# A change to a kernel

A Trainium2 kernel in raw Bass. Each change is traced through the code before it is run; then its result is given, and at the end why.

## The inputs

From the reference program:

~~~python
D_MODEL = 1024
BATCH = 1
SEQ = 256
DEPTH = 1
GLA_HEADS = 4
GLA_DK = 64
GLA_DV = 128
GLA_GATE_RANK = 16
GLA_GATE_TEMP = 16.0
GLA_CHUNK = 64
SWA_HEADS = 8
SWA_KV_HEADS = 2
SWA_HEAD_DIM = 64
SWA_WINDOW = 128
SWA_BLOCK = 128
PEER_HEADS = 8
PEER_N_KEYS = 128
PEER_N_EXPERTS = PEER_N_KEYS * PEER_N_KEYS
PEER_QUERY_DIM = 256
PEER_TOPK = 16
PEER_TOKEN_BLOCK = 128
RMS_EPS = 1e-6
GLA_QK_WIDTH = GLA_HEADS * GLA_DK
GLA_WIDTH = GLA_HEADS * GLA_DV
SWA_WIDTH = SWA_HEADS * SWA_HEAD_DIM
SWA_KV_WIDTH = SWA_KV_HEADS * SWA_HEAD_DIM
MIX_WIDTH = GLA_WIDTH + SWA_WIDTH
IN_WIDTH = 2 * GLA_QK_WIDTH + GLA_WIDTH + GLA_GATE_RANK + GLA_WIDTH + SWA_WIDTH + 2 * SWA_KV_WIDTH
DEPTH_2 = 2
N_HEADS = 8
HEAD_DIM = D_MODEL // N_HEADS
Q_LORA = 256
KV_LORA = 128
IDX_HEADS = 8
IDX_DIM = 64
IDX_TOPK_MAX = 256
N_KV_GROUPS = 2
HEADS_PER_GROUP = N_HEADS // N_KV_GROUPS
CMP_LEN = 32
CMP_STRIDE = 16
CMP_HID = 256
SLC_BLK = 64
N_SLC_MAX = 16
WIN = 512
D_FF = 4 * D_MODEL
Q_BLK = 128
def setup_inputs(seed=0):
    out = dict(first_inputs(seed))
    for name, value in second_inputs(seed + 1).items():
        if name != "x":
            out[name + "_2"] = value
    return out
def setup_inputs(seed=0):
    import zlib
    import numpy as np
    out = dict(_drawn_inputs(seed))
    spreads = {}
    factors = {'norm2_g': 3.291,
     'b_gla_alpha': 2.944,
     'gla_norm_g': 3.818,
     'swa_norm_g': 3.269,
     'g_attn_2': 2.708,
     'g_mlp_2': 15.709,
     'a_g_q_lat_2': 3.11,
     'a_g_kv_lat_2': 8.0,
     'a_g_k_idx_2': 3.164,
     'g_kv_shared_2': 200.0,
     'cmp_pos_k_2': 28.37,
     'g_final_2': 175.449,
     'cmp_pos_v_2': 64.0}
    for name, (base, spread) in spreads.items():
        noise = np.random.default_rng([zlib.crc32(name.encode()), seed]).standard_normal(out[name].shape)
        drawn = base * np.exp(spread * noise) if base else spread * noise
        out[name] = __import__('jax').numpy.asarray(drawn.astype(out[name].dtype))
    for name, factor in factors.items():
        out[name] = (out[name] * factor).astype(out[name].dtype)
    return out
~~~

## The kernel

This version passes the check below. Parts that the changes do not touch are left out, as marked.

~~~python
from contextlib import ExitStack
import concourse.bass as bass
from concourse import mybir
ALU = mybir.AluOpType
ACT = mybir.ActivationFunctionType
F32 = mybir.dt.float32
BF16 = mybir.dt.bfloat16
F32R = mybir.dt.float32r
U32 = mybir.dt.uint32
I32 = mybir.dt.int32
AX = mybir.AxisListType.X
P = 128
T = 256
TT = T // P
D = 1024
C = D // P
# ... lines 17 to 25 left out
PH, NKEY, TOPK = 8, 128, 16
NH, HD = 8, 128
IH, IDIM, ITOP = 8, 64, 64
QL = 256
NB = 32
CL, CS, NCMP = 32, 16, 15
HID = 256
# ... lines 33 to 39 stand in the diff
    SLOT[_name] = _n
    _n += _k
NSLOT = _n
MOD = 6 * C
ARING = 4
GATED_FROM = 40
GROUPS = T // 4
_USES = [("w_in", 18), ("w_out", 8), ("peer_q", 16), ("peer_u", 128), ("a_in", 4), ("q_idx", 2), ("a_o", 8),
         ("mlp0", 32), ("kv", 12), ("b_in", 8), ("b_o", 8), ("mlp1", 32)]
USE, _n = {}, 0
for _name, _k in _USES:
    USE[_name] = _n
# ... lines 52 to 66 left out
BODY = 8
_COLS = [("b_ada", 48), ("n1", 8), ("n2", 8), ("b_alpha", 2), ("gla_g", 4), ("swa_g", 4), ("fin", 8),
         ("attn", 16), ("mlp", 16), ("q_lat", 2), ("kv_lat", 1), ("k_idx", 1), ("kv_sh", 8), ("fin2", 8),
         ("pos_k", 32), ("pos_v", 32)]
COL, _n = {}, 0
for _name, _k in _COLS:
    COL[_name] = _n
    _n += _k
# ... lines 75 to 81 stand in the diff
    units += [("nsa", tt, h, b, b == 0, b == 1) for tt in range(TT) for h in range(NH) for b in range(2)]
    return units
UNITS = attention_units()
SPAN = {k: (min(i for i, u in enumerate(UNITS) if u[0] == k), 1 + max(i for i, u in enumerate(UNITS) if u[0] == k))
        for k in ("swa", "dsa", "nsa")}
OUTNO = []
for _u in UNITS:
    OUTNO.append((OUTNO[-1] if OUTNO else -1) + (1 if _u[4] else 0))
SEMS = """c_loaded x_loaded cols_loaded small_loaded xn_ready h_scaled h_chunks h2_sq h2_sum h2_scaled h2_hi h2_lo consts_made casts_made c_silu ada_used chain_dve chain_act chain_pool slots_used evacs alr_psum
alr_copied z_psum squares sums roots normed la_parts ex_ready ex_done gla_ops kl_psum kl_copied gla_scores
# ... lines 92 to 98 stand in the diff
cmp_t_copied out_ready out_stored""".split()
def build(nc, xT_d, c_d, cols_d, ada_d, weights_d, small_d, alpha_d, keys_d, relb_d, onehot_d, sinks_d, out_d):
    ctx = ExitStack()
    with ctx:
# ... lines 103 to 122 left out
        XT = sb("XT", [P, C, T])
        Xh, Xl = sb("Xh", [P, C, T], F32R), sb("Xl", [P, C, T], F32R)
        scr = sb("scr", [P, 2 * D])
        sq = sb("sq", [P, C, T])
        R = sb("R", [P, 3 * T])
        tk = sb("tk", [P, 2304])
        ones = sb("ones", [P, P])
# ... lines 130 to 132 left out
        cols = sb("cols", [P, NCOL])
        mod = sb("mod", [P, 48])
        gain = sb("gain", [P, 2 * C])
        eps = sb("eps", [P, 1])
        stats = sb("stats", [P, 16])
# ... lines 138 to 202 left out
        qT, oT = area("back", NH, T), area("back", NH, T)
        small = area("back", C, 32)
        cq, ckv, ki = area("back", 2, T), area("back", T), area("back", T)
        qi, qa = area("back", 4, T), area("back", NH, T)
        ckvT = area("back", TT, P)
# ... lines 208 to 212 left out
        HS = area("back", C, T)
# ... lines 214 to 227 left out
        HTb = area("back", C, T)
        act_h, act_l = area_r("act_h", 4, T), area_r("act_l", 4, T)
        pacc = ctx.enter_context(nc.psum_tensor("pacc", [P, C, T], F32))
        paccf = pacc[:, :, :].rearrange("p a b -> p (a b)")
        pu = ctx.enter_context(nc.psum_tensor("pu", [P, 2, 512], F32))
        pm = ctx.enter_context(nc.psum_tensor("pm", [P, 512], F32))
        pn = ctx.enter_context(nc.psum_tensor("pn", [P, 512], F32))
        iota_ps = paccf[:, 3 * 512:3 * 512 + P]
        row_dram = nc.dram_tensor("bias_row", (NH, P, BROW), F32, kind="Internal").ap()
        def slot(n):
            return ring[:, n % RING, :]
        def column(name, i=0):
            return cols[:, COL[name] + i:COL[name] + i + 1]
        def strided(view, dims):
            a = view.ap
            return bass.AP(tensor=view.tensor, offset=view.offset, ap=[list(a[0])] + [list(d) for d in dims])
# ... lines 244 to 246 left out
        def score_psum(u):
            return (pm[:, 0:T], pn[:, 0:T], pu[:, 0, 0:T], pu[:, 1, 0:T])[u % 4]
# ... lines 249 to 251 left out
        for wide in (scr, tk, early_h, early_l, kp.rearrange("p a b -> p (a b)")):
            first_rows += [wide[:, k * D:(k + 1) * D] for k in range(2)]
        first_rows += [rs.rearrange("p a b -> p (a b)"), vg.rearrange("p a b c -> p (a b c)")]
        def mod_row(n):
            return first_rows[n] if n < 2 * C else aring[:, n % ARING, :]
        def row_bank(h):
            return paccf[:, h % 2 * 512:(h % 2 + 1) * 512]
        def entry(e):
# ... lines 260 to 265 stand in the diff
            return paccf[:, (512, 1536)[u % 2]:(512, 1536)[u % 2] + T]
        def out_psum(w, rows):
            return paccf[rows, (1024, 0)[w % 2]:(1024, 0)[w % 2] + P]
        def keys_of(u):
# ... lines 270 to 272 left out
        halves = (slice(0, 512), slice(512, D))
        def split_high(act, name, k, g=None):
            n = SLOT[name] + k
            act.wait_ge(slot_full[n % RING], tick(g, BODY // RING * 16, 16 * (n // RING + 1)))
            act.wait_ge(s["slots_used"], tick(g, BODY, n - 1))
            for half in halves:
                nc.scalar.activation(ring_hi[:, n % 2, half], ring[:, n % RING, half], ACT.Copy).then_inc(s["split_hi"], 1)
# ... lines 280 to 287 left out
        def _(sp):
            for dst, src, sem in ((cols[:, :], cols_d, "cols_loaded"), (relb[0:NB, :], relb_d, "small_loaded"),
# ... lines 290 to 297 left out
            with sp.Fori(1, NSLOT // RING) as g:
                for k in range(RING):
                    sp.wait_ge(s["slots_used"], g * RING + (k + 1 - RING))
# ... lines 301 to 303 left out
            sp.dma_start(out_d, sq[:, :, :].rearrange("p a b -> p (a b)")).then_inc(s["out_stored"], 16)
            sp.wait_ge(s["out_stored"], 16)
        @block.gpsimd
        def _(pool):
            n = [0]
            def step(ins):
                n[0] += 1
                ins.then_inc(s["chain_pool"], 1)
                pool.wait_ge(s["chain_pool"], n[0])
# ... lines 313 to 340 left out
            nc.gpsimd.memset(big[:, mid_hi:NKEY, :], 1.0).then_inc(s["ones_set"], 1)
# ... lines 342 to 350 left out
            pool.wait_ge(s["slots_used"], SLOT["peer_q"])
            for i in range(2 * PH):
                split_low(pool, nc.gpsimd, "peer_q", i)
            with pool.Fori(0, NKEY // BODY) as g:
                for k in range(BODY):
                    split_low(pool, nc.gpsimd, "peer_u", k, g)
            pool.wait_ge(s["x_ready"], 2)
            pool.wait_ge(s["row_stored"], 16)
            for h in range(NH):
# ... lines 360 to 365 stand in the diff
                                         pattern=[[P, TT], [-CS, 16]], channel_multiplier=1))
            step(nc.gpsimd.affine_select(out=blk, in_=blk, compare_op=ALU.is_ge, fill=0.0, base=0,
                                         pattern=[[-16, NH]], channel_multiplier=1))
            step(nc.gpsimd.affine_select(out=blk, in_=blk, compare_op=ALU.is_ge, fill=0.0, base=15,
# ... lines 370 to 392 left out
        def _(pe):
            mm = nc.tensor.matmul
            def wait_slot(n):
                pe.wait_ge(slot_full[n % RING], 16 * (n // RING + 1))
            def project(n, e, rhs):
                wait_slot(n)
                if e >= 2:
                    pe.wait_ge(s["evacs"], e - 1)
                for c in range(C):
                    last = mm(entry(e), slot(n)[:, c * P:(c + 1) * P], rhs[:, c, :],
                              start=(c == 0), stop=(c == C - 1))
                last.then_inc(s["slots_used"], 1)
            def project_tokens(n, e, lhs):
                wait_slot(n)
                pe.wait_ge(s["evacs"], e - 1)
# ... lines 408 to 411 left out
                last.then_inc(s["slots_used"], 1)
            def norm_sum(k, chunks=C):
                pe.wait_ge(s["squares"], SQUARED[k])
                for c in range(chunks):
                    last = mm(pn[:, 0:T], ones[:, :], sq[:, c, :], start=(c == 0), stop=(c == chunks - 1))
                last.then_inc(s["sums"], 1)
# ... lines 418 to 459 left out
            def token_slot(name, k, xh, xl, g):
                n = SLOT[name] + k
                for half, w in enumerate(halves):
                    split_ready(name, k, half, g)
                    for tt in range(TT):
                        out = paccf[:, tt * D + half * 512:tt * D + (half + 1) * 512]
                        rows = slice(tt * P, (tt + 1) * P)
# ... lines 467 to 478 left out
            def attend(kind, query, keys, values, extra=None):
# ... lines 480 to 494 left out
                def products(u):
# ... lines 496 to 499 left out
                    rows, per_key = values(u)
# ... lines 501 to 542 left out
            for h in range(GH):
                for c in range(NCHUNK):
                    for i in range(NSUB):
                        rows = slice((c % 2) * 64, (c % 2) * 64 + 64)
# ... lines 547 to 558 left out
            for c in range(3):
                for h in range(GH):
                    rows = slice((c % 2) * 64, (c % 2) * 64 + 64)
# ... lines 562 to 566 left out
            for h in range(GH):
                for c in range(NCHUNK):
                    rows = slice((c % 2) * 64, (c % 2) * 64 + 64)
# ... lines 570 to 638 left out
            last.then_inc(s["lists_psum"], 1)
            with pe.Fori(GATED_FROM // BODY, (GATED_FROM + GROUPS) // BODY) as g:
                for k in range(BODY):
                    up_slot("peer_u", k, USE["peer_u"] + k, g, BODY)
                    pe.wait_ge(s["onehots"], tick(g, BODY, k - GATED_FROM + 1))
                    pe.wait_ge(s["combined"], tick(g, BODY, k - GATED_FROM + 1))
# ... lines 645 to 648 left out
                    last.then_inc(s["products"], 1)
# ... lines 650 to 652 left out
            def open_acc():
                for b in range(2 * 4):
                    last = mm(paccf[:, b * T:(b + 1) * T], zeros[:, 0:P], zeros[:, :], start=(b % 2 == 0), stop=False,
                              skip_group_check=True)
                return last
            def close_acc():
                for b in range(2 * 4):
                    last = mm(paccf[:, b * T:(b + 1) * T], zeros[:, 0:P], zeros[:, :], start=False, stop=True,
                              skip_group_check=True)
                last.then_inc(s["acc_done"], 1)
            pe.wait_ge(s["combined"], GROUPS + 2)
            pe.wait_ge(s["weighted"], GROUPS + 2)
            open_acc()
            with pe.Fori(0, NKEY // BODY) as g:
                for k in range(BODY):
                    pe.wait_ge(s["slice_lo"], g * BODY + (k + 1))
# ... lines 669 to 691 stand in the diff
                for h in range(4):
                    for r in range(2):
# ... lines 694 to 707 stand in the diff
            pe.wait_ge(s["q_copied"], 1)
            n = SLOT["uk"]
            wait_slot(n)
# ... lines 711 to 727 stand in the diff
            n = SLOT["uv"]
            wait_slot(n)
            for h in range(NH):
                last = mm(pacc[:, h, :], slot(n)[:, h * P:(h + 1) * P], oT[:, h, :], start=True, stop=True)
            last.then_inc(s["slots_used"], 1)
            for i in range(C):
                up_slot("a_o", i, USE["a_o"] + i, None, 0, "a_o" if i == 0 else None)
# ... lines 735 to 760 left out
            for kv in range(2):
                for i in range(8):
# ... lines 763 to 767 left out
                    last.then_inc(s["slots_used"], 1)
# ... lines 769 to 820 left out
        def _(act):
            n = [0]
            def step(ins):
                n[0] += 1
                ins.then_inc(s["chain_act"], 1)
                act.wait_ge(s["chain_act"], n[0])
            def f(out, in_, func, **k):
                return nc.scalar.activation(out, in_, func, **k)
            def squares(src, dst):
                f(dst, src, ACT.Square).then_inc(s["squares"], 1)
            def root(k, width=D):
                act.wait_ge(s["sums"], k)
                f(R[:, 0:T], pn[:, 0:T], ACT.Sqrt, scale=1.0 / width, bias=eps[:, 0:1]).then_inc(s["roots"], 1)
# ... lines 834 to 843 left out
            def evac(n_slot, dst, src, **k):
                act.wait_ge(s["slots_used"], n_slot + 1)
                f(dst, src, k.pop("func", ACT.Copy), **k).then_inc(s["evacs"], 1)
            def attend(kind, out_of):
# ... lines 848 to 862 left out
                def outs(u):
                    if UNITS[u][5]:
                        rows, dst = out_of(u)
# ... lines 866 to 888 left out
            for c in range(C):
                act.wait_ge(s["h_scaled"], c + 1)
                f(HTf[:, c, :], HTf[:, c, :], ACT.Identity, bias=mod[:, 2 * c + 1:2 * c + 2],
                  scale=mod[:, 2 * c:2 * c + 1]).then_inc(s["h_chunks"], 1)
# ... lines 893 to 985 left out
            def expert_tile(k, g=None):
                act.wait_ge(s["slots_used"], tick(g, BODY, SLOT["peer_u"] + k + 1))
                dst = big[:, k, :] if g is None else big[:, bass.ds(g * BODY + k, 1), :]
                f(dst, entry(USE["peer_u"] + k), ACT.Gelu).then_inc(s["evacs"], 1)
            def gated_tile(k, place, g=None):
                act.wait_ge(s["slots_used"], tick(g, BODY, SLOT["peer_u"] + k + 1))
                act.wait_ge(s["weighted"], tick(g, BODY, k - GATED_FROM + 1))
                f(place, entry(USE["peer_u"] + k), ACT.Gelu).then_inc(s["evacs"], 1)
            def value_slice(k, g=None):
                src = big[:, k, :] if g is None else big[:, bass.ds(g * BODY + k, 1), :]
                f(vh[:, k % 2, :], src, ACT.Copy).then_inc(s["slice_hi"], 1)
# ... lines 997 to 1003 left out
            f(tk[:, 1024:1280], tk[:, 1024:1280], ACT.Exp).then_inc(s["gates_exp"], 1)
            act.wait_ge(s["lists_psum"], 1)
# ... lines 1006 to 1009 left out
            last.then_inc(s["lists_copied"], 1)
# ... lines 1011 to 1014 left out
            act.wait_ge(s["combined"], GROUPS + 2)
# ... lines 1016 to 1022 left out
            act.wait_ge(s["weighted"], NKEY - GATED_FROM + 2)
            with act.Fori(0, NKEY // BODY - 1) as g:
                for k in range(BODY):
                    split_high(act, "peer_v", k + 2, g)
                    value_slice(k + 2, g)
            for k in range(NKEY - BODY, NKEY - 2):
                split_high(act, "peer_v", k + 2)
# ... lines 1030 to 1071 stand in the diff
            both_high(pacc)
            split_high(act, "a_o", 1)
            def after_product(product, name):
                for i in range(C):
                    act.wait_ge(s["evacs"], USE[product] + i + 1)
# ... lines 1077 to 1082 left out
            def mlp(name, x_no, tiles):
                root(NORM[name])
                def hidden_tile(k, g=None):
                    j, done = k % 4, (k // BODY) * 4 + k % 4
                    act.wait_ge(s["evacs"], tick(g, 4, USE[name] + done + 1))
                    f(act_t[:, j, :], relu_t[:, j, :], ACT.Square)
                    f(act_h[:, j, :], relu_t[:, j, :], ACT.Square).then_inc(s["act_hi"], 1)
# ... lines 1090 to 1110 left out
            act.wait_ge(s["slots_used"], SLOT["kv"] + 8)
            act.wait_ge(s["normed"], NORM["attn1"])
            both_high(HTb)
            for kv in range(2):
                act.wait_ge(s["slots_used"], SLOT[("w1k", "w1v")[kv]] + 8)
                f(hgelu[0:2 * NCMP, kv, :], (pm, pn)[kv][0:2 * NCMP, 0:HID], ACT.Gelu_apprx_tanh).then_inc(s["hid_gelu"], 1)
            act.wait_ge(s["hid_psum"], 1)
            f(hid.rearrange("p a b c -> p (a b) c"),
              paccf[:, 0:P].rearrange("p (a c) -> p a c", c=32)[:, :, 0:2 * NCMP], ACT.Copy).then_inc(s["hid_copied"], 1)
            act.wait_ge(s["slots_used"], SLOT["w2"] + 1)
# ... lines 1121 to 1144 left out
        def _(dve):
            v = nc.vector
            n = [0]
            def step(ins):
                n[0] += 1
                ins.then_inc(s["chain_dve"], 1)
                dve.wait_ge(s["chain_dve"], n[0])
# ... lines 1152 to 1158 left out
            def scaled(dst, src, gains, k, width=T):
                dve.wait_ge(s["roots"], k)
                step(v.reciprocal(R[:, 0:T], R[:, 0:T]))
                for c in range(len(gains)):
                    last = v.scalar_tensor_tensor(dst[:, c, :], src[:, c, :], gains[c], R[:, 0:T], ALU.mult, ALU.mult)
                return last
            def attend(kind, bias, gate=None, filler=None):
# ... lines 1166 to 1177 left out
                def normed(u):
# ... lines 1179 to 1310 left out
            v.tensor_copy(stats[:, 0:1], stats[:, 0:1]).then_inc(s["normed"], 1)
# ... lines 1312 to 1321 left out
                    v.tensor_tensor(XT[:, i, :], entry(e), XT[:, i, :], ALU.add).then_inc(s["evacs"], 1)
# ... lines 1323 to 1342 left out
                        v.tensor_tensor(XT[:, i, :], entry(e), XT[:, i, :], ALU.add).then_inc(s["evacs"], 1)
# ... lines 1344 to 1347 left out
                v.tensor_copy(stats[:, 0:1], stats[:, 0:1]).then_inc(s["x_ready"], 1)
# ... lines 1349 to 1363 left out
            v.tensor_copy(stats[:, 0:1], stats[:, 0:1]).then_inc(s["x_ready"], 1)
# ... lines 1365 to 1371 left out
            v.tensor_copy(stats[:, 0:1], stats[:, 0:1]).then_inc(s["normed"], 1)
# ... lines 1373 to 1440 left out
            def second_keys(j, g=None):
# ... lines 1442 to 1445 left out
                last.then_inc(s["onehots"], 1)
            def combine(j, g=None):
                dve.wait_ge(s["products"], tick(g, BODY, j + 1 - (GATED_FROM if g is not None else 0)))
                w = big[:, :, j * 4:j * 4 + 4] if g is None else big[:, :, bass.ds(g * 4 * BODY + (4 * j - 4 * GATED_FROM), 4)]
                dve.wait_ge(s["weighted"], tick(g, BODY, j + 2 - (GATED_FROM if g is not None else 0)))
                v.tensor_tensor(w, (pm, pn)[j % 2][:, :].rearrange("p (t e) -> p e t", t=4), w, ALU.mult)\
                    .then_inc(s["combined"], 1)
            def weigh(k, place, g=None):
                dve.wait_ge(s["evacs"], tick(g, BODY, USE["peer_u"] + k + 1))
                w = big[:, k, :] if g is None else big[:, bass.ds(g * BODY + k, 1), :].rearrange("p a b -> p (a b)")
                v.tensor_tensor(w, place, w, ALU.mult).then_inc(s["weighted"], 1)
# ... lines 1457 to 1460 left out
            v.tensor_copy(stats[:, 0:1], stats[:, 0:1]).then_inc(s["combined"], 2)
            v.tensor_copy(stats[:, 1:2], stats[:, 1:2]).then_inc(s["weighted"], 2)
            dve.wait_ge(s["ones_set"], 1)
# ... lines 1464 to 1467 left out
            with dve.Fori(GATED_FROM // BODY, (GATED_FROM + GROUPS) // BODY - 1) as g:
                for k in range(BODY):
                    combine(k, g)
                    first_keys(k + 2, g)
                    dve.wait_ge(s["combined"], tick(g, BODY, k - GATED_FROM + 3))
                    weigh(k, slab_psum(k), g)
                    second_keys(k + 2, g)
            for j in range(GROUPS - BODY, GROUPS):
# ... lines 1476 to 1478 left out
                dve.wait_ge(s["combined"], j + 3)
# ... lines 1480 to 1482 left out
            for k in range(GATED_FROM + GROUPS, NKEY):
                if k + 2 >= NKEY:
                    slice_low(k + 2 - NKEY)
                    split_low(dve, v, "peer_v", k + 2 - NKEY)
                weigh(k, slab_psum(k))
            dve.wait_ge(s["weighted"], NKEY - GATED_FROM + 2)
            with dve.Fori(0, NKEY // BODY - 1) as g:
# ... lines 1490 to 1517 stand in the diff
                L = (tt + 1) * P
                dve.wait_ge(s["rel_relu"], i + 1)
                if i % IH:
                    dve.wait_ge(s["rel_added"], i)
                    v.scalar_tensor_tensor(score[:, tt, 0:L], rel[:, i % 4, 0:L], wi[:, tt, h:h + 1], score[:, tt, 0:L],
                                           ALU.mult, ALU.add).then_inc(s["rel_added"], 1)
# ... lines 1524 to 1527 left out
            for r in range(ITOP // 8):
# ... lines 1529 to 1531 left out
                    last = v.max(top8[:, tt, :], src[:, tt, 0:L])
                step(last)
                for tt in range(TT):
                    L = (tt + 1) * P
# ... lines 1536 to 1541 stand in the diff
            step(last)
            dve.wait_ge(s["bias_ready"], 1)
            def dsa_bias(u, S, ps):
                tt, h = UNITS[u][1:3]
                L = keys_of(u)
                step(v.tensor_tensor(S, ps, Bt[:, h, T - L:T], ALU.add))
# ... lines 1548 to 1553 stand in the diff
            def mlp_out(name, k):
                inverse_root(NORM[name])
                v.tensor_copy(stats[:, 0:1], stats[:, 0:1]).then_inc(s["normed"], 1)
                def relu(k, g=None):
                    j, done = k % 4, (k // BODY) * 4 + k % 4
                    dve.wait_ge(s["slots_used"], tick(g, BODY, SLOT[name] + k + 1))
                    v.scalar_tensor_tensor(relu_t[:, j, :], entry(USE[name] + j), 0.0, R[:, 0:T], ALU.max, ALU.mult)\
                        .then_inc(s["evacs"], 1)
# ... lines 1562 to 1583 left out
            dve.wait_ge(s["acc_done"], 2)
            for c in range(C):
                v.tensor_tensor(XT[:, c, :], pacc[:, c, :], XT[:, c, :], ALU.add).then_inc(s["x_chunks"], 1)
# ... lines 1587 to 1591 left out
            def kv_out(i):
                dve.wait_ge(s["slots_used"], SLOT["kv"] + i + 1)
                if i < 8:
                    v.tensor_tensor(KV[:, KV_TILES[i], :], entry(USE["kv"] + i), R[:, 0:T], ALU.mult).then_inc(s["evacs"], 1)
                else:
                    v.tensor_copy(KV[:, KV_TILES[i], :], entry(USE["kv"] + i)).then_inc(s["evacs"], 1)
# ... lines 1598 to 1603 left out
                last = v.scalar_tensor_tensor(HTb[:, i, :], XT[:, i, :], column("attn", C + i), R[:, 0:T], ALU.mult, ALU.mult)
# ... lines 1605 to 1657 left out
            def nsa_bias(u, S, ps):
                L = keys_of(u)
                v.tensor_tensor(S, ps, Bt[:, UNITS[u][2], T - L:T], ALU.add).then_inc(s["att_biased"], 1)
# ... lines 1661 to 1667 left out
            dve.wait_ge(s["acc_done"], 3)
            v.tensor_tensor(XT[:, :, :], pacc[:, :, :], XT[:, :, :], ALU.add).then_inc(s["x_ready"], 1)
            dve.wait_ge(s["x_ready"], 4)
            scaled(sq, XT, [column("fin2", c) for c in range(C)], NORM["fin2"]).then_inc(s["out_ready"], 1)
def kernel(**inputs):
# ... lines 1673 to 1676 left out
    def tiles(w):
        return w.reshape(C, P, -1, P).transpose(2, 1, 0, 3).reshape(-1, P, D)
# ... lines 1679 to 1688 left out
    a_in = a["a_w_in_2"][0]
    kidx = a_in[:, 384:448]
    a_tiles = tiles(np.concatenate([a_in[:, :384], kidx, kidx], axis=1))
    def rows2(w):
        return w.reshape(2, P, -1, 512).transpose(2, 1, 0, 3).reshape(-1, P, D)
    def mlp(l):
        up = tiles(a["w_up_2"][l]).reshape(-1, 4, P, D)
        down = a["w_down_2"][l].reshape(-1, 4, P, D)
        return np.concatenate([up, down], axis=1).reshape(-1, P, D)
    def w1(w):
        return w.reshape(8, 4, P, HID).transpose(0, 2, 1, 3).reshape(8, P, D)
    w2 = np.concatenate([w.reshape(2, P, P).transpose(1, 0, 2).reshape(P, 256)
                         for w in (a["cmp_w2_k_2"], a["cmp_w2_v_2"])] + [np.zeros((P, 512), np.float32)], axis=1)[None]
# ... lines 1702 to 1709 stand in the diff
    small = np.concatenate([alr, a_in[:, 448:456], b_in[:, D:]], axis=1).reshape(C, P, 48).transpose(1, 0, 2)
    def cols(x):
        return x.reshape(-1, P).T
    by_chunk = [i for c in range(C) for i in (C + c, c)] + list(range(2 * C, MOD))
    k_idx_g = a["a_g_k_idx_2"][0]
    columns = np.concatenate([
        cols(a["b_ada"][0])[:, by_chunk], cols(a["norm1_g"][0]), cols(a["norm2_g"][0]), cols(a["b_gla_alpha"][0]),
# ... lines 1717 to 1740 left out
~~~

## The check

Each version is built for the chip and then run in the instruction-level simulator with its race detector on. The run must end, and the outputs must be finite and agree with the reference within bounds. A version can fail by a data race, a semaphore race, a deadlock, NaN or inf, wrong values, a read of memory that it has not written, or a refusal by the build. The simulator fills memory that was never written with NaN and refuses most reads of bytes that still belong to an earlier tile.

## Change 1, to the kernel above

~~~diff
--- before.py
+++ after.py
@@ -33,7 +33,7 @@
 FF = 4096
 BROW = 384
 _COUNTS = [("w_in", 18), ("w_out", 8), ("peer_q", 16), ("peer_u", 128),
-           ("peer_v", 128), ("a_in", 4), ("uq", 2), ("q_idx", 1), ("uk", 1), ("uv", 1), ("a_o", 8), ("mlp0", 64),
+           ("peer_v", 128), ("a_in", 4), ("q_idx", 1), ("uq", 2), ("uk", 1), ("uv", 1), ("a_o", 8), ("mlp0", 64),
            ("kv", 8), ("kv_t", 4), ("w1k", 8), ("w1v", 8), ("w2", 1), ("b_in", 8), ("b_o", 8), ("mlp1", 64)]
 SLOT, _n = {}, 0
 for _name, _k in _COUNTS:
@@ -75,7 +75,7 @@
 NCOL = _n
 NORMS = ["n1", "gla", "swa", "n2", "fin", "attn0", "lat", "mlp0", "attn1", "mlp1", "fin2"]
 NORM = {n: i + 1 for i, n in enumerate(NORMS)}
-SQUARED = {n: i + 1 for i, n in enumerate(n for n in NORMS if n not in ("mlp0", "attn1", "mlp1"))}
+SQUARED = {n: i + 1 for i, n in enumerate(n for n in NORMS if n not in ("fin", "attn0", "lat", "mlp0", "attn1", "mlp1"))}
 def attention_units():
     units = [("swa", tt, j + 4 * half, 0, True, True) for tt in range(TT) for j in range(4) for half in range(2)]
     units += [("dsa", tt, h, 0, True, True) for tt in range(TT) for h in range(NH)]
@@ -92,7 +92,7 @@
 gla_scores_masked state_psum states_ready intra_psum inter_psum intra_copied gla_o_ready gla_done att_scored
 att_biased att_max att_exp att_normed att_transposed att_copied att_pv att_out peer_scored peer_copied
 peer_read split_hi split_lo split_lo_pool x_hi x_split raw_hi raw_lo raw_sq sum_ready x_chunks slice_hi slice_lo act_hi gate_logits gates_exp lists_ready
-lists_psum lists_copied ones_set onehots products combined weighted acc_copied turned acc_done x_ready widx_psum
+lists_psum lists_copied ones_set onehots products combined weighted acc_copied turned acc_done x_ready fin_x fin_sq fin_in hs_in latents lat_sq lat_scaled q_in ckv_in widx_psum
 widx_copied rel_psum rel_relu rel_added causal_done relb_spread row_psum row_copied row_stored bias_loaded
 bias_ready q_copied qabs_copied ckv_psum ckv_copied act_tiles hs_ready windows_ready hid_gelu hid_psum
 hid_copied hid_spread kc_copied vc_ready gate_psum gate_exp cmp_psum cmp_shifted cmp_exp cmp_ready cmp_t
@@ -260,6 +260,12 @@
             return pu[:, e % 2, 0:T]
         def slab_psum(k):
             return (paccf[:, 0:T], paccf[:, 1024:1024 + T])[k % 2] if k < GATED_FROM + GROUPS else (pm, pn)[k % 2][:, 0:T]
+        fin_w = tk[:, 0:D].rearrange("p (a b) -> p a b", b=P)
+        fin_col = tk[:, D:D + 2 * C]
+        r_own, r_both, r_both2 = R[:, 0:T], R[:, T:2 * T], R[:, 2 * T:3 * T]
+        lat = tk[:, D + T:D + 4 * T]
+        def latent(i):
+            return paccf[:, i * 512:i * 512 + T]
         def turned_acc(c):
             return (pu[:, 0, :], pu[:, 1, :], pm[:, :], pn[:, :])[c // 2][:, c % 2 * T:(c % 2 + 1) * T]
         def turned_psum(u):
@@ -360,6 +366,14 @@
                 src = bass.AP(tensor=row_dram.tensor, offset=h * P * BROW + P - 1, ap=[[BROW - 1, P], [1, T]])
                 pool.dma_start(Bt[:, h, :], src).then_inc(s["bias_loaded"], 16)
             pool.dma_start(small, small_d[:, :, 16:48]).then_inc(s["bias_loaded"], 16)
+            pool.wait_ge(s["normed"], NORM["fin"])
+            pool.wait_ge(s["fin_in"], C)
+            pool.wait_ge(s["fin_sq"], C)
+            for c in range(C):
+                step(nc.gpsimd.tensor_tensor(XT[:, c, :], XT[:, c, :], r_own, ALU.mult))
+            for c in range(C):
+                last = nc.gpsimd.tensor_scalar(XT[:, c, :], XT[:, c, :], column("fin", c), None, ALU.mult)
+            last.then_inc(s["x_ready"], 1)
             step(nc.gpsimd.memset(cmask, 1.0))
             step(nc.gpsimd.memset(blk, 1.0))
             step(nc.gpsimd.affine_select(out=cmask, in_=cmask, compare_op=ALU.is_ge, fill=0.0, base=1 - CL,
@@ -669,23 +683,56 @@
                     token_slot("peer_v", k, vh[:, k % 2, :], vl[:, k % 2, :], g)
             close_acc()
             turn_back(1)
-            norm_sum("fin")
-            norm_sum("attn0")
-            pe.wait_ge(s["normed"], NORM["attn0"])
-            for i in range(4):
-                project(SLOT["a_in"] + i, USE["a_in"] + i, HTb)
+            def latent_slot(i, ready):
+                n = SLOT["a_in"] + i
+                wait_slot(n)
+                for c in range(C):
+                    if ready:
+                        pe.wait_ge(s["fin_in"], c + 1)
+                    last = mm(latent(i), slot(n)[:, c * P:(c + 1) * P], HTb[:, c, :], start=(c == 0), stop=(c == C - 1))
+                last.then_inc(s["slots_used"], 1)
+            latent_slot(0, True)
+            pe.wait_ge(s["fin_x"], 4)
+            for c in range(C):
+                pe.wait_ge(s["fin_sq"], c + 1)
+                mm(pu[:, 0, 0:T], ones[:, :], sq[:, c, :], start=(c == 0), stop=(c == C - 1), skip_group_check=True)
+                last = mm(pu[:, 1, 0:T], fin_w[:, c, :], sq[:, c, :], start=(c == 0), stop=(c == C - 1), skip_group_check=True)
+            last.then_inc(s["sums"], 2)
+            for i in range(1, 4):
+                latent_slot(i, False)
+            pe.wait_ge(s["fin_x"], C)
+            pe.wait_ge(s["lat_sq"], 2)
+            mm(pn[:, 0:T], ones[:, :], sq[:, 0, :], start=True, stop=False)
+            mm(pn[:, 0:T], ones[:, :], sq[:, 1, :], start=False, stop=True)
+            pe.wait_ge(s["lat_sq"], 4)
+            mm(pm[:, :], ones[:, :], sq[:, 2:4, :], start=True, stop=True).then_inc(s["sums"], 1)
+            n, e = SLOT["q_idx"], USE["q_idx"]
+            wait_slot(n)
+            pe.wait_ge(s["roots"], NORM["attn0"])
+            pe.wait_ge(s["evacs"], USE["a_in"] + 2)
+            for j in range(4):
+                for r in range(2):
+                    last = mm(pu[:, (e + j // 2) % 2, j % 2 * T:(j % 2 + 1) * T], slot(n)[:, r * 512 + j * P:r * 512 + (j + 1) * P], cq[:, r, :],
+                              start=(r == 0), stop=(r == 1))
+            last.then_inc(s["slots_used"], 1)
             pe.wait_ge(s["bias_loaded"], 16 * (NH + 1))
+            pe.wait_ge(s["hs_in"], 1)
+            pe.wait_ge(s["lat_scaled"], 1)
             for tt in range(TT):
                 for c in range(C):
-                    last = mm(pm[:, tt * 8:tt * 8 + 8], HTb[:, c, tt * P:(tt + 1) * P], small[:, c, 0:8],
+                    last = mm(pm[:, tt * 8:tt * 8 + 8], HS[:, c, tt * P:(tt + 1) * P], small[:, c, 0:8],
                               start=(c == 0), stop=(c == C - 1))
             last.then_inc(s["widx_psum"], 1)
-            pe.wait_ge(s["squares"], SQUARED["lat"])
+            pe.wait_ge(s["evacs"], e + 2)
             pe.wait_ge(s["widx_copied"], 1)
-            mm(pn[:, 0:T], ones[:, :], sq[:, 0, :], start=True, stop=False)
-            mm(pn[:, 0:T], ones[:, :], sq[:, 1, :], start=False, stop=True)
-            mm(pm[:, :], ones[:, :], sq[:, 2:4, :], start=True, stop=True).then_inc(s["sums"], 1)
-            pe.wait_ge(s["normed"], NORM["lat"])
+            for i in range(TT * IH):
+                tt, h = i // IH, i % IH
+                rows = slice((h % 2) * 64, (h % 2) * 64 + 64)
+                if i >= 4:
+                    pe.wait_ge(s["rel_relu"], i - 3)
+                mm(score_psum(i)[:, 0:(tt + 1) * P], qi[rows, h // 2, tt * P:(tt + 1) * P], ki[rows, 0:(tt + 1) * P],
+                   start=True, stop=True).then_inc(s["rel_psum"], 1)
+            pe.wait_ge(s["q_in"], 1)
             for i in range(2):
                 n = SLOT["uq"] + i
                 wait_slot(n)
@@ -694,14 +741,8 @@
                         last = mm(pacc[:, 4 * i + h, :], slot(n)[:, r * 512 + h * P:r * 512 + (h + 1) * P], cq[:, r, :],
                                   start=(r == 0), stop=(r == 1))
                 last.then_inc(s["slots_used"], 1)
-            n, e = SLOT["q_idx"], USE["q_idx"]
-            wait_slot(n)
-            pe.wait_ge(s["evacs"], e)
-            for j in range(4):
-                for r in range(2):
-                    last = mm(pu[:, (e + j // 2) % 2, j % 2 * T:(j % 2 + 1) * T], slot(n)[:, r * 512 + j * P:r * 512 + (j + 1) * P], cq[:, r, :],
-                              start=(r == 0), stop=(r == 1))
-            last.then_inc(s["slots_used"], 1)
+            pe.wait_ge(s["rel_relu"], TT * IH)
+            pe.wait_ge(s["ckv_in"], 1)
             for tt in range(TT):
                 last = nc.tensor.transpose(pn[:, tt * P:(tt + 1) * P], ckv[:, tt * P:(tt + 1) * P], ident[:, :])
             last.then_inc(s["ckv_psum"], 1)
@@ -711,17 +752,8 @@
             for h in range(NH):
                 last = mm(pacc[:, h, :], slot(n)[:, h * P:(h + 1) * P], qT[:, h, :], start=True, stop=True)
             last.then_inc(s["slots_used"], 1)
-            pe.wait_ge(s["evacs"], e + 2)
             pe.wait_ge(s["ckv_copied"], 1)
-            for i in range(TT * IH):
-                tt, h = i // IH, i % IH
-                rows = slice((h % 2) * 64, (h % 2) * 64 + 64)
-                if i >= 4:
-                    pe.wait_ge(s["rel_relu"], i - 3)
-                mm(score_psum(i)[:, 0:(tt + 1) * P], qi[rows, h // 2, tt * P:(tt + 1) * P], ki[rows, 0:(tt + 1) * P],
-                   start=True, stop=True).then_inc(s["rel_psum"], 1)
             pe.wait_ge(s["qabs_copied"], 1)
-            pe.wait_ge(s["rel_relu"], TT * IH)
             attend("dsa", lambda u: qa[:, UNITS[u][2], UNITS[u][1] * P:(UNITS[u][1] + 1) * P],
                    lambda u: ckv[:, 0:keys_of(u)], lambda u: (slice(0, P), [ckvT[:, k, :] for k in range(TT)]))
             pe.wait_ge(s["att_out"], OUTNO[SPAN["dsa"][1] - 1] + 1)
@@ -1030,42 +1062,38 @@
                 value_slice(k + 2)
             act.wait_ge(s["acc_done"], 1)
             f(scr[:, 0:D], paccf[:, 0:D], ACT.Copy).then_inc(s["acc_copied"], 1)
-            act.wait_ge(s["x_ready"], 2)
-            squares(XT[:, :, :], sq[:, :, :])
-            root(NORM["fin"])
-            act.wait_ge(s["x_ready"], 3)
-            squares(XT[:, :, :], sq[:, :, :])
-            root(NORM["attn0"])
+            for c in range(C):
+                act.wait_ge(s["fin_x"], c + 1)
+                f(sq[:, c, :], XT[:, c, :], ACT.Square).then_inc(s["fin_sq"], 1)
+            act.wait_ge(s["sums"], NORM["attn0"])
+            f(r_own, pu[:, 0, 0:T], ACT.Sqrt, scale=1.0 / D, bias=eps[:, 0:1]).then_inc(s["roots"], 1)
+            def latent_square(i):
+                act.wait_ge(s["slots_used"], SLOT["a_in"] + i + 1)
+                f(sq[:, i, :], latent(i), ACT.Square).then_inc(s["lat_sq"], 1)
+            act.wait_ge(s["normed"], NORM["fin"])
+            f(r_both, r_both, ACT.Sqrt, scale=1.0 / D, bias=eps[:, 0:1]).then_inc(s["roots"], 1)
             for i in range(4):
-                evac(SLOT["a_in"] + i, (cq[:, 0, :], cq[:, 1, :], ckv, ki)[i], entry(USE["a_in"] + i))
-            act.wait_ge(s["evacs"], USE["a_in"] + 4)
-            f(sq[:, 0:2, :], cq, ACT.Square)
-            f(sq[:, 2, :], ckv, ACT.Square)
-            squares(ki, sq[:, 3, :])
+                latent_square(i)
+            act.wait_ge(s["lat_scaled"], 1)
+            f(lat[:, T:3 * T], lat[:, T:3 * T], ACT.Sqrt, scale=1.0 / P, bias=eps[:, 0:1])
+            f(lat[:, 0:T], lat[:, 0:T], ACT.Sqrt, scale=1.0 / QL, bias=eps[:, 0:1]).then_inc(s["roots"], 1)
             act.wait_ge(s["widx_psum"], 1)
             f(wi, pm[:, 0:TT * IH].rearrange("p (a b) -> p a b", a=TT), ACT.Copy,
               scale=float(IH) ** -0.5 * float(IDIM) ** -0.5).then_inc(s["widx_copied"], 1)
-            act.wait_ge(s["sums"], NORM["lat"])
-            f(R[:, 0:T], pn[:, 0:T], ACT.Sqrt, scale=1.0 / QL, bias=eps[:, 0:1])
-            f(R[:, T:3 * T], pm[:, :], ACT.Sqrt, scale=1.0 / P, bias=eps[:, 0:1]).then_inc(s["roots"], 1)
-            for i in range(2):
-                act.wait_ge(s["slots_used"], SLOT["uq"] + i + 1)
-                last = f(qT[:, 4 * i:4 * i + 4, :], pacc[:, 4 * i:4 * i + 4, :], ACT.Copy)
-            last.then_inc(s["q_copied"], 1)
-            act.wait_ge(s["slots_used"], SLOT["q_idx"] + 1)
-            for j in range(2):
-                f(qi[:, 2 * j:2 * j + 2, :], pu[:, (USE["q_idx"] + j) % 2, :].rearrange("p (a b) -> p a b", a=2), ACT.Copy)\
-                    .then_inc(s["evacs"], 1)
-            act.wait_ge(s["ckv_psum"], 1)
-            f(ckvT, pn[:, 0:T].rearrange("p (a b) -> p a b", a=TT), ACT.Copy).then_inc(s["ckv_copied"], 1)
-            act.wait_ge(s["slots_used"], SLOT["uk"] + 1)
-            f(qa, pacc[:, :, :], ACT.Copy, scale=float(HD) ** -0.5).then_inc(s["qabs_copied"], 1)
             for i in range(TT * IH):
                 tt = i // IH
                 act.wait_ge(s["rel_psum"], i + 1)
                 if i >= 4:
                     act.wait_ge(s["rel_added"], i - 3)
                 f(rel[:, i % 4, 0:(tt + 1) * P], score_psum(i)[:, 0:(tt + 1) * P], ACT.Relu).then_inc(s["rel_relu"], 1)
+            for i in range(2):
+                act.wait_ge(s["slots_used"], SLOT["uq"] + i + 1)
+                last = f(qT[:, 4 * i:4 * i + 4, :], pacc[:, 4 * i:4 * i + 4, :], ACT.Copy)
+            last.then_inc(s["q_copied"], 1)
+            act.wait_ge(s["ckv_psum"], 1)
+            f(ckvT, pn[:, 0:T].rearrange("p (a b) -> p a b", a=TT), ACT.Copy).then_inc(s["ckv_copied"], 1)
+            act.wait_ge(s["slots_used"], SLOT["uk"] + 1)
+            f(qa, pacc[:, :, :], ACT.Copy, scale=float(HD) ** -0.5).then_inc(s["qabs_copied"], 1)
             split_high(act, "a_o", 0)
             attend("dsa", lambda u: (slice(0, P), oT[:, UNITS[u][2], UNITS[u][1] * P:(UNITS[u][1] + 1) * P]))
             act.wait_ge(s["slots_used"], SLOT["uv"] + 1)
@@ -1490,28 +1518,65 @@
                 for k in range(BODY):
                     split_low(dve, v, "peer_v", k + 2, g)
                     slice_low(k + 2, g)
+            step(v.tensor_tensor(fin_col[:, 0:C], cols[:, COL["fin"]:COL["fin"] + C], cols[:, COL["attn"]:COL["attn"] + C], ALU.mult))
+            step(v.tensor_tensor(fin_col[:, C:2 * C], cols[:, COL["fin"]:COL["fin"] + C], cols[:, COL["fin"]:COL["fin"] + C], ALU.mult))
+            def squared_weights(c):
+                v.tensor_scalar(fin_w[:, c, :], ones[:, :], fin_col[:, C + c:C + c + 1], None, ALU.mult)
             for k in range(NKEY - BODY, NKEY - 2):
                 split_low(dve, v, "peer_v", k + 2)
                 slice_low(k + 2)
+                squared_weights(k - (NKEY - BODY))
+            squared_weights(C - 2)
+            squared_weights(C - 1)
             dve.wait_ge(s["acc_done"], 1)
             v.tensor_copy(scr[:, D:2 * D], paccf[:, D:2 * D]).then_inc(s["acc_copied"], 1)
-            for i in range(C):
-                dve.wait_ge(s["turned"], i // 2 + 1)
-                last = v.scalar_tensor_tensor(XT[:, i, :], turned_acc(i), mod[:, 40 + i:41 + i], XT[:, i, :],
-                                              ALU.mult, ALU.add)
-            last.then_inc(s["x_ready"], 1)
-            dve.wait_ge(s["x_ready"], 2)
-            scaled(XT, XT, [column("fin", c) for c in range(C)], NORM["fin"]).then_inc(s["x_ready"], 1)
-            dve.wait_ge(s["x_ready"], 3)
-            v.tensor_copy(stats[:, 0:1], stats[:, 0:1]).then_inc(s["normed"], 1)
-            scaled(HTb, XT, [column("attn", c) for c in range(C)], NORM["attn0"]).then_inc(s["normed"], 1)
+            def attn_in(c):
+                dve.wait_ge(s["fin_x"], c + 1)
+                v.tensor_scalar(HTb[:, c, :], XT[:, c, :], fin_col[:, c:c + 1], None, ALU.mult).then_inc(s["fin_in"], 1)
+            for c in range(C):
+                dve.wait_ge(s["turned"], c // 2 + 1)
+                v.scalar_tensor_tensor(XT[:, c, :], turned_acc(c), mod[:, 40 + c:41 + c], XT[:, c, :],
+                                       ALU.mult, ALU.add).then_inc(s["fin_x"], 1)
+                if c:
+                    attn_in(c - 1)
+            attn_in(C - 1)
+            v.tensor_copy(stats[:, 0:1], stats[:, 0:1]).then_inc(s["x_ready"], 1)
+            dve.wait_ge(s["roots"], NORM["fin"])
+            step(v.reciprocal(r_own, r_own))
+            step(v.tensor_tensor(r_both2, r_own, r_own, ALU.mult))
+            v.tensor_tensor(r_both, pu[:, 1, 0:T], r_both2, ALU.mult).then_inc(s["normed"], 1)
+            dve.wait_ge(s["roots"], NORM["attn0"])
+            step(v.reciprocal(r_both, r_both))
+            step(v.tensor_tensor(r_both, r_both, r_own, ALU.mult))
+            step(v.tensor_tensor(r_both2, r_both, r_both, ALU.mult))
+            for i in range(2):
+                dve.wait_ge(s["lat_sq"], i + 1)
+                v.scalar_tensor_tensor(cq[:, i, :], latent(i), column("q_lat", i), r_both, ALU.mult, ALU.mult)\
+                    .then_inc(s["evacs"], 1)
+            dve.wait_ge(s["fin_in"], C)
+            for c in range(C):
+                last = v.tensor_tensor(HS[:, c, :], HTb[:, c, :], r_both, ALU.mult)
+            last.then_inc(s["hs_in"], 1)
+            dve.wait_ge(s["lat_sq"], 4)
+            v.scalar_tensor_tensor(ki, latent(3), column("k_idx"), r_both, ALU.mult, ALU.mult).then_inc(s["evacs"], 1)
+            v.scalar_tensor_tensor(ckv, latent(2), column("kv_lat"), r_both, ALU.mult, ALU.mult).then_inc(s["evacs"], 1)
+            dve.wait_ge(s["sums"], NORM["lat"])
+            v.tensor_tensor(lat[:, T:3 * T].rearrange("p (a b) -> p a b", a=2), pm[:, :].rearrange("p (a b) -> p a b", a=2),
+                            strided(r_both2[:, 0:1], [[0, 2], [1, T]]), ALU.mult)
+            step(v.tensor_tensor(lat[:, 0:T], pn[:, 0:T], r_both2, ALU.mult))
+            v.tensor_copy(stats[:, 0:1], stats[:, 0:1]).then_inc(s["lat_scaled"], 1)
+            dve.wait_ge(s["evacs"], USE["a_in"] + 4)
             dve.wait_ge(s["roots"], NORM["lat"])
-            step(v.reciprocal(R[:, 0:3 * T], R[:, 0:3 * T]))
-            for i in range(2):
-                v.scalar_tensor_tensor(cq[:, i, :], cq[:, i, :], column("q_lat", i), R[:, 0:T], ALU.mult, ALU.mult)
-            v.scalar_tensor_tensor(ckv, ckv, column("kv_lat"), R[:, T:2 * T], ALU.mult, ALU.mult)
-            v.scalar_tensor_tensor(ki, ki, column("k_idx"), R[:, 2 * T:3 * T], ALU.mult, ALU.mult)\
-                .then_inc(s["normed"], 1)
+            step(v.reciprocal(lat[:, 2 * T:3 * T], lat[:, 2 * T:3 * T]))
+            v.tensor_tensor(ki, ki, lat[:, 2 * T:3 * T], ALU.mult)
+            step(v.reciprocal(lat[:, 0:T], lat[:, 0:T]))
+            dve.wait_ge(s["slots_used"], SLOT["q_idx"] + 1)
+            for j in range(2):
+                v.tensor_tensor(qi[:, 2 * j:2 * j + 2, :], pu[:, (USE["q_idx"] + j) % 2, :].rearrange("p (a b) -> p a b", a=2),
+                                strided(lat[:, 0:1], [[0, 2], [1, T]]), ALU.mult).then_inc(s["evacs"], 1)
+            v.tensor_tensor(cq, cq, strided(lat[:, 0:1], [[0, 2], [1, T]]), ALU.mult).then_inc(s["q_in"], 1)
+            step(v.reciprocal(lat[:, T:2 * T], lat[:, T:2 * T]))
+            v.tensor_tensor(ckv, ckv, lat[:, T:2 * T], ALU.mult).then_inc(s["ckv_in"], 1)
             dve.wait_ge(s["widx_copied"], 1)
             for i in range(TT * IH):
                 tt, h = i // IH, i % IH
@@ -1536,6 +1601,7 @@
                     src = score if r == 0 else work
                     last = v.match_replace(work[:, tt, 0:L], top8[:, tt, :], src[:, tt, 0:L], -3.0e38)
                 step(last)
+            dve.wait_ge(s["x_ready"], 2)
             for tt in range(TT):
                 L = (tt + 1) * P
                 last = v.tensor_scalar(selb[:, tt, 0:L], work[:, tt, 0:L], -2.0e38, NEG, ALU.is_gt, ALU.mult)
@@ -1548,6 +1614,8 @@
                 v.tensor_tensor(S, S, selb[:, tt, 0:L], ALU.add).then_inc(s["att_biased"], 1)
             split_low(dve, v, "a_o", 0)
             attend("dsa", dsa_bias)
+            dve.wait_ge(s["x_ready"], 3)
+            v.tensor_copy(stats[:, 0:1], stats[:, 0:1]).then_inc(s["normed"], 2)
             both_low("a_o", pacc)
             split_low(dve, v, "a_o", 1)
             raw_residual("a_o", "mlp0")
@@ -1702,8 +1770,8 @@
     b_in = a["b_w_in_2"][0]
     weights = np.concatenate([
         tiles(np.concatenate([qg, kg, rg, qs, ks, vg, vs], axis=1)), tiles(w_out),
-        tiles(a["w_peer_q"][0]), u, v, a_tiles, rows2(a["a_w_uq_2"][0].reshape(QL, -1)),
-        rows2(a["a_w_q_idx_2"][0].reshape(QL, -1)), a["a_w_uk_2"][0].transpose(2, 1, 0).reshape(1, P, D),
+        tiles(a["w_peer_q"][0]), u, v, a_tiles, rows2(a["a_w_q_idx_2"][0].reshape(QL, -1)),
+        rows2(a["a_w_uq_2"][0].reshape(QL, -1)), a["a_w_uk_2"][0].transpose(2, 1, 0).reshape(1, P, D),
         a["a_w_uv_2"][0].reshape(1, P, D), tiles(a["a_w_o_2"][0]), mlp(0), tiles(a["w_kv_shared_2"])[list(KV_TILES)],
         w1(a["cmp_w1_k_2"]), w1(a["cmp_w1_v_2"]), w2, tiles(b_in[:, :D]), tiles(a["b_w_o_2"][0]), mlp(1)])
     assert weights.shape == (NSLOT, P, D)
~~~

### Trace

1. Hunks in diff order.
- `_COUNTS`: `q_idx` moves before `uq`; the last hunk reorders the host weights.
- `SQUARED` drops `fin`, `attn0` and `lat`.
- `SEMS` gains nine names.
- New views: `fin_w` = tk[0:1024], `fin_col` = tk[1024:1040], `lat` = tk[1280:2048], three thirds of R, and `latent(i)` in pacc bank i.
- Pool scales XT in place and posts `x_ready`.
- PE: latent slots, two sums in pu, latent sums in pn/pm, then q_idx, widx, rel, uq, ckv transpose, uk.
- ACT: `fin_sq`, roots, `lat_sq`, relu before the q copies.
- DVE: XT, HTb, r_both, cq/ki/ckv, HS, qi. Later it waits on `x_ready` 2 and 3 and posts `normed` by 2.

2. Slot order. `_COUNTS` gives a_in(4), q_idx(1), uq(2), uk. The host array gives a_tiles, q_idx, uq, uk, and PE consumes in that order. Totals are unchanged, so the counts of `slots_used` and `slot_full` hold.

3. Do the shared counters still meet their constants?
- `sums`: n2 leaves 4, then +2 gives 6 and +1 gives 7. ACT waits for NORM["attn0"]=6, and DVE waits for 7.
- `roots`: r_own gives 5, r_both 6, lat 7.
- `normed`: the r_both product gives 5, and the later +2 gives 7, so mlp0 makes 8.
- `squares`: three increments leave and three names leave `SQUARED`, so fin2 becomes 5.
- `evacs`: cq, cq, ki, ckv give USE["a_in"]+4, and two qi writes give e+2. All come from DVE.
- `x_ready`: the old code's fin and final waits (2, 3, 4) imply 1 beforehand. DVE now makes 2, Pool 3, the end 4. Pool has passed its wait for 2 before it posts 3.

4. First chunks. For c=0 DVE waits `turned` 1, writes XT[0] and posts `fin_x` 1. For c=1 it writes XT[1], then `attn_in(0)` waits `fin_x` 1 and writes HTb[0]. The last is `attn_in(7)`, which waits for 8. ACT squares chunk c after `fin_x` c+1. Each same-engine read follows a semaphore wait, which closes the hazard where the Trainium skill's VectorE page says the pipeline DRAIN does not protect a read after write.

5. Does `latent_slot(0, True)` overwrite the expert accumulator in bank 0 while ACT copies it? It follows `turn_back(1)`, whose turned chunks cover both token tiles in `scr`, so it needs both copies. Its own wait is in left-out lines; the printed order is PE program order. The turned data sits in pu, pm and pn, so bank 0 holds nothing else needed.

6. Can PE write pu while DVE still reads turned chunks? Chunks 0 to 3 use pu, and `pe.wait_ge(s["fin_x"], 4)` precedes the sums. Chunks 4 to 7 use pm and pn, and `fin_x` C precedes the pn/pm sums. The two interleaved sum groups are in separate banks of pu, so neither start clears the other's written bits.

7. Arithmetic of the fused norm. fin_w[:,c,:] is ones times fin², so pu[1] is the sum of fin²x². Times r_own², through the root with scale 1/D and eps, reciprocal, times r_own: this is the combined factor for x·fin·attn. HTb holds x·fin·attn, because `fin_col[:, 0:C]` is fin times attn. The values match the two sequential norms.

8. r_both hand-over: DVE writes it with `normed` 5, ACT waits for 5 and roots in place, and DVE waits `roots` 6. ACT reads pu[0] before roots 5, and DVE reads pu[1] before normed 5, so PE's `roots` 6 wait before q_idx covers both reads.

9. Latents. ACT squares bank i after that slot's count while PE fills another bank. DVE reads bank 0 after `lat_sq` 1, bank 1 after 2, and banks 3 and 2 after 4, so the two never share a bank. The overwritten sq[:, 0..3] was read by PE before `sums` 6, which ACT awaited. PE's sums wait `lat_sq` 2 and 4.

10. Layout: pm[0:256] sums sq[2] (ckv) into lat[T:2T]; pm[256:512] sums sq[3] (ki) into lat[2T:3T]. ki duplicates its 64 columns, so 1/P is right. lat[0:T] uses 1/QL. PE multiplies q_idx with cq before its latent norm, and DVE applies lat[0:T] to qi along tokens: equal by linearity. cq is rescaled only after `slots_used` SLOT["q_idx"]+1, and uq waits `q_in`.

11. pm reuse: DVE reads pm and pn, posts `lat_scaled`, PE then writes widx in pm. Rel u=0 uses pm after `widx_copied`; u=1 uses pn, already read; u=2 and 3 use pu after `evacs` e+2. A middle trip i=8 waits `rel_relu` 5; the last, i=15, waits 12. ki and qi are complete at e+2, since the ki multiply precedes them in DVE's in-order queue.

12. Removed waits. PE's `normed` lat wait is replaced by `q_in`, `ckv_in` and `evacs`. The transpose into pn waits `rel_relu` 16. uq writes pacc after `q_in`, later than DVE's last latent read; uk still waits `q_copied`. `attend` still has `ckv_copied` and `qabs_copied`.

13. Pool. It reads r_own after `normed` 5 and writes XT after `fin_in` 8 and `fin_sq` 8, so no reader of the raw XT remains. Each first-loop multiply is stepped; the second loop touches distinct chunks. Each Q7 core keeps its own partitions in order, so the last completion covers the earlier ones. Operands are all SBUF, legal for Pool. DVE waits `x_ready` 3 before the residual, and the next printed root into R[0:T] follows that.

14. Is the added `dve.wait_ge(s["x_ready"], 2)` before selb meant to protect against Pool? Two is DVE's own count, so it orders nothing against Pool. But selb is not XT in any printed line, and the consumer of XT waits 3.

15. Cycle search: DVE needs ACT roots, ACT needs `normed` 5 and `slots_used`, and PE needs fin_in and fin_sq, all upstream. Relu needs `rel_added`, and DVE's rel loop follows work needing q_idx, lat roots and `widx_copied`. PE's `bias_loaded` wait needs Pool past `x_ready` 2, posted before DVE waits on `roots` 5. No cycle appears.

16. Reuse of tk. Its earlier gate use at 1024:1280 precedes the expert groups DVE has waited out. Whether rel, score or a peer_v buffer shares tk is in left-out lines. HS and HTb are both printed `area("back")` views; offsets are unseen. HS is read by PE before uq, so the ACT write to qT comes after it.

17. Forecast. No printed line gives a fault. The riskiest new access is Pool's in-place XT scaling beside ACT and DVE readers, closed by `pool.wait_ge(s["fin_in"], C)` and `pool.wait_ge(s["fin_sq"], C)`, with `dve.wait_ge(s["x_ready"], 3)` on the consumer side. The remaining doubt is aliasing of tk and the back area. A pass is expected.

Verdict before the run: it passes the check (chance of passing: 80 in 100).

### Result

The version passed the check. It also gave the right result on a Trainium2 chip.

## Why change 1 passed

A near version failed with a data race:

~~~text
RaceCondition: Single-core race (core 0)
READ(R_58) without proper synchronization with prior op WRITE(R_58) which is DVE instruction #1455, but this READ is only synchronized with DVE instructions through #1454.
Prior Instruction I-9542 : DVE TensorTensor wait:S[chain_dve]>=127 out=[dt.float32@R_58_set+512:[[768, 128], [1, 256]]] in=[dt.float32@R_58_set+256:[[768, 128], [1, 256]], dt.float32@R_58_set+256:[[768, 128], [1, 256]]] op=AluOpType.mult 
Current Instruction I-9560 : DVE TensorTensor wait:S[sums]>=7 out=[dt.float32@tk_59_set+1536:[[2304, 128], [1, 512]]] in=[dt.float32@pm_set:[[512, 128], [1, 512]], dt.float32@R_58_set+512:[[768, 128], [0, 2], [1, 256]]] op=AluOpType.mult 
~~~

From that version to this one:

~~~diff
--- before.py
+++ after.py
@@ -76,5 +76,5 @@
 NORMS = ["n1", "gla", "swa", "n2", "fin", "attn0", "lat", "mlp0", "attn1", "mlp1", "fin2"]
 NORM = {n: i + 1 for i, n in enumerate(NORMS)}
-SQUARED = {n: i + 1 for i, n in enumerate(n for n in NORMS if n not in ("mlp0", "attn1", "mlp1"))}
+SQUARED = {n: i + 1 for i, n in enumerate(n for n in NORMS if n not in ("fin", "attn0", "lat", "mlp0", "attn1", "mlp1"))}
 def attention_units():
     units = [("swa", tt, j + 4 * half, 0, True, True) for tt in range(TT) for j in range(4) for half in range(2)]
@@ -1549,5 +1549,5 @@
             step(v.reciprocal(r_both, r_both))
             step(v.tensor_tensor(r_both, r_both, r_own, ALU.mult))
-            v.tensor_tensor(r_both2, r_both, r_both, ALU.mult)
+            step(v.tensor_tensor(r_both2, r_both, r_both, ALU.mult))
             for i in range(2):
                 dve.wait_ge(s["lat_sq"], i + 1)
@@ -1566,4 +1566,5 @@
             step(v.tensor_tensor(lat[:, 0:T], pn[:, 0:T], r_both2, ALU.mult))
             v.tensor_copy(stats[:, 0:1], stats[:, 0:1]).then_inc(s["lat_scaled"], 1)
+            dve.wait_ge(s["evacs"], USE["a_in"] + 4)
             dve.wait_ge(s["roots"], NORM["lat"])
             step(v.reciprocal(lat[:, 2 * T:3 * T], lat[:, 2 * T:3 * T]))
~~~

The easiest place to break is `r_both2`, written and then read on the same engine. DVE writes it as `r_both` squared, and later multiplies the latent sums in `pm` and `pn` by it. The waits in between, `lat_sq`, `fin_in` and `sums`, count ACT work, earlier DVE chunk work and PE work. None of them counts the write of `r_both2`.

This version closes that with `step(v.tensor_tensor(r_both2, r_both, r_both, ALU.mult))`. `step` posts `chain_dve` and makes DVE wait for it.

The near version has the multiply without `step`. Its message names I-9542, which writes `R_58` at offset 512 (2·T, so `r_both2`), and I-9560, the `pm` multiply that waits only for `sums` 7. The read is ordered through DVE instruction #1454, while the write is #1455.

The rule comes from the message: between two DVE instructions, issue order does not replace a wait. The VectorE page agrees that DRAIN does not make a same-engine read after write safe. That page also says one intervening DVE op removed the stale read it measured. Here the `cq`, `HS`, `ki` and `ckv` operations intervene, so harm on a chip is unlikely (the near version on a chip: not run).

For `ki` and `ckv`, the later `step` on `lat[:, 0:T]` is itself followed by a DVE wait before they are multiplied in place.

The trace in hindsight. The forecast was right. Steps 3, 6, 8 and 13 carried it: the counter totals, the reuse of `pu`, the `r_both` hand-over and Pool's scaling of XT. The gap is the real risk: step 4 tests same-engine reads only for the `XT` chunks that `attn_in` reads, step 7 stops at the arithmetic, and step 10 gives the layout of `lat` without asking what orders `r_both2` before its readers. The `step` around that write is never quoted. Steps 5 and 16 rested on left-out lines, for the waits in `turn_back` and for aliasing of `tk` and the `back` area; the clean run settles both for this version in the simulator, and the chip run gave the right values.

To carry over. When a change adds a chain of VectorE operations in raw Bass, list each value written and read again on that engine, and find between them an explicit drain or a wait that counts that write or a later DVE compute instruction (not a nop); waits on ACT or PE work that do not depend on the write do not order it.
